# A change to a kernel

A Trainium2 kernel in Tile. Each change is traced through the code before it is run; then its result is given, and at the end why.

## The inputs

From the reference program:

~~~python
D_MODEL = 2048
BATCH = 1
SEQ = 256
DEPTH = 2
CHUNK = 64
Q_BLOCK = 128
N_A_LAYERS = DEPTH // 2
N_B_LAYERS = DEPTH - N_A_LAYERS
EPS = 1e-6
GLA_HEADS = 4
GLA_QK_DIM = D_MODEL // 2
GLA_V_DIM = D_MODEL
GLA_DK = GLA_QK_DIM // GLA_HEADS
GLA_DV = GLA_V_DIM // GLA_HEADS
GLA_GATE_RANK = 16
GLA_GATE_TAU = 16.0
GLA_IN_DIM = 2 * GLA_QK_DIM + 2 * GLA_V_DIM + GLA_GATE_RANK
SB_HEADS = 16
SB_HEAD_DIM = D_MODEL // SB_HEADS
SB_KV_HEADS = 4
SB_GROUP = SB_HEADS // SB_KV_HEADS
SB_KV_DIM = SB_KV_HEADS * SB_HEAD_DIM
D_FF = 4 * D_MODEL
kernel_name = "yoco_gla_stickbreaking_hybrid"
_first_inputs = setup_inputs
_narrow_inputs = setup_inputs
_drawn_inputs = setup_inputs
def setup_inputs(seed: int = 0) -> dict:
    key = jax.random.key(seed)
    ks = jax.random.split(key, 16)
    def nrm(k, shape, fan_in):
        return jax.random.normal(k, shape, jnp.float32) * (fan_in ** -0.5)
    def gain(k, shape):
        return 1.0 + 0.01 * jax.random.normal(k, shape, jnp.float32)
    return {
        "x": jax.random.normal(ks[0], (BATCH, SEQ, D_MODEL), jnp.float32),
        "norm1_g": gain(ks[1], (DEPTH, D_MODEL)),
        "norm2_g": gain(ks[2], (DEPTH, D_MODEL)),
        "gla_w_in": nrm(ks[3], (N_A_LAYERS, D_MODEL, GLA_IN_DIM), D_MODEL),
        "gla_w_gate_up": nrm(ks[4], (N_A_LAYERS, GLA_GATE_RANK, GLA_QK_DIM), GLA_GATE_RANK),
        "gla_b_gate": 0.1 * jax.random.normal(ks[5], (N_A_LAYERS, GLA_QK_DIM), jnp.float32),
        "gla_head_g": gain(ks[6], (N_A_LAYERS, GLA_DV)),
        "gla_w_out": nrm(ks[7], (N_A_LAYERS, GLA_V_DIM, D_MODEL), GLA_V_DIM),
        "kv_norm_g": gain(ks[8], (D_MODEL,)),
        "kv_w": nrm(ks[9], (D_MODEL, 2 * SB_KV_DIM), D_MODEL),
        "sb_w_q": nrm(ks[10], (N_B_LAYERS, D_MODEL, SB_HEADS * SB_HEAD_DIM), D_MODEL),
        "sb_w_out": nrm(ks[11], (N_B_LAYERS, SB_HEADS * SB_HEAD_DIM, D_MODEL), SB_HEADS * SB_HEAD_DIM),
        "mlp_w_up": nrm(ks[12], (DEPTH, D_MODEL, D_FF), D_MODEL),
        "mlp_w_down": nrm(ks[13], (DEPTH, D_FF, D_MODEL), D_FF),
        "final_g": gain(ks[14], (D_MODEL,)),
    }
def setup_inputs(seed=0):
    import zlib
    import numpy as np
    out = dict(_first_inputs(seed))
    spreads = {}
    factors = {'norm1_g': 4.491, 'norm2_g': 5.073, 'gla_head_g': 8.0, 'kv_norm_g': 8.0, 'final_g': 5.561}
    for name, (base, spread) in spreads.items():
        noise = np.random.default_rng([zlib.crc32(name.encode()), seed]).standard_normal(out[name].shape)
        drawn = base * np.exp(spread * noise) if base else spread * noise
        out[name] = __import__('jax').numpy.asarray(drawn.astype(out[name].dtype))
    for name, factor in factors.items():
        out[name] = (out[name] * factor).astype(out[name].dtype)
    return out
def setup_inputs(seed=0):
    out = dict(_narrow_inputs(seed))
    wider = {'norm2_g': 4.46, 'gla_head_g': 4.25, 'kv_norm_g': 9.81, 'final_g': 6.28}
    for name, times in wider.items():
        mean = out[name].mean()
        out[name] = (mean + times * (out[name] - mean)).astype(out[name].dtype)
    return out
def setup_inputs(seed=0):
    import zlib
    import numpy as np
    out = dict(_drawn_inputs(seed))
    spreads = {}
    factors = {}
    for name, (base, spread) in spreads.items():
        noise = np.random.default_rng([zlib.crc32(name.encode()), seed]).standard_normal(out[name].shape)
        drawn = base * np.exp(spread * noise) if base else spread * noise
        out[name] = __import__('jax').numpy.asarray(drawn.astype(out[name].dtype))
    for name, factor in factors.items():
        out[name] = (out[name] * factor).astype(out[name].dtype)
    return out
~~~

## The kernel

This version passes the check below. Lines that stand in the diff are not repeated here, as marked.

~~~python
import math
from contextlib import ExitStack
import concourse.bass as bass
import concourse.tile as tile
from concourse import mybir
# ... lines 6 to 12 stand in the diff
P = 128
D = 2048
KT = D // P
T = 256
NT = T // P
FF = 8192
NQ = FF // D
CH = 512
NCH = D // CH
EPS = 1e-6
GLA_H = 4
DK = 256
DV = 512
TAU = 16.0
LEVELS = (64, 32, 16, 8, 4, 2, 1)
KVH = 4
GRP = 4
HD = 128
@with_exitstack
# ... lines 32 to 37 stand in the diff
    wsp = ctx.enter_context(tc.tile_pool(name="wsp", bufs=3))
    tmp = ctx.enter_context(tc.tile_pool(name="tmp", bufs=12))
    half = ctx.enter_context(tc.tile_pool(name="half", bufs=4))
    stat = ctx.enter_context(tc.tile_pool(name="stat", bufs=3))
    psB = ctx.enter_context(tc.tile_pool(name="psB", bufs=2, space=bass.MemoryType.PSUM))
    psA = ctx.enter_context(tc.tile_pool(name="psA", bufs=4, space=bass.MemoryType.PSUM))
    psM = ctx.enter_context(tc.tile_pool(name="psM", bufs=2, space=bass.MemoryType.PSUM))
    def t512(name, dt=F32):
# ... lines 46 to 78 stand in the diff
            def low():
                PE.matmul(ps[:, 0:T], wl[:, o:o + P], act[:, kt, 0:T], start=False, stop=False)
            if first:
                high()
                low()
# ... lines 84 to 108 stand in the diff
        y = stat.tile([P, n], F32, tag=f"rs_y{n}", name="rs_y")
        z = stat.tile([P, n], F32, tag=f"rs_z{n}", name="rs_z")
        S.activation(y, u, AF.Ln)
        S.activation(y, y, AF.Exp, scale=-0.5)
        V.tensor_tensor(z, y, y, op=ALU.mult)
        V.tensor_tensor(z, z, u, op=ALU.mult)
        V.tensor_scalar(z, z, -0.5, 1.5, op0=ALU.mult, op1=ALU.add)
        V.tensor_tensor(out, y, z, op=ALU.mult)
# ... lines 117 to 169 stand in the diff
    def spread(col, out, scale):
        ps = psm("spread")
        for t in range(NT):
            dg = half.tile([P, P], F32, tag="dg", name="dg", bufs=2)
            V.tensor_scalar(dg, ident, col[:, t:t + 1], scale, op0=ALU.mult, op1=ALU.mult)
            PE.matmul(ps[:, t * P:(t + 1) * P], ones, dg, start=t == 0, stop=t == NT - 1,
                      skip_group_check=True)
        V.tensor_copy(out, ps[:, 0:T])
    def feed(c, targets):
        for j2 in range(2):
            ps = psm("tr")
            for j in range(2):
                f = c * 4 + j2 * 2 + j
                for t in range(NT):
                    PE.transpose(ps[:, j * T + t * P:j * T + (t + 1) * P], h[:, t, f * P:(f + 1) * P], ident)
            for j in range(2):
                f = c * 4 + j2 * 2 + j
                src = ps[:, j * T:(j + 1) * T]
                for act, gi in targets:
                    g = gains[:, gi, f:f + 1]
# ... lines 190 to 234 stand in the diff
        for f in range(2):
            ft = 2 * hd + f
            PE.matmul(psg[:, f * T:(f + 1) * T], wgate[:, ft * P:(ft + 1) * P], alow,
                      start=f == 0, stop=f == 1, skip_group_check=True)
        for f in range(2):
            ft = 2 * hd + f
# ... lines 241 to 313 stand in the diff
                PE.matmul(po, st[0], vv[0], start=True, stop=True)
            else:
                PE.matmul(po, sx, vv[0], start=True, stop=False)
                PE.matmul(po, st[1], vv[1], start=False, stop=True)
# ... lines 318 to 329 stand in the diff
                for t in range(NT):
                    c = (j2 * 2 + j) * P
                    PE.transpose(ps[:, j * T + t * P:j * T + (t + 1) * P], gs[t][:, c:c + P], ident)
            f = hd * 4 + j2 * 2
# ... lines 334 to 354 stand in the diff
                V.scalar_tensor_tensor(y, s, 0.0, s, op0=ALU.max, op1=ALU.mult)
# ... lines 356 to 371 stand in the diff
        r = stat.tile([P, NT], F32, tag="rstd", name=name)
        rstd_of(ssq, r)
        r2 = stat.tile([P, NT], F32, tag="rstd2", name=name + "2")
        V.tensor_tensor(r2, r, r, op=ALU.mult)
# ... lines 376 to 383 stand in the diff
        if c == 0:
# ... lines 385 to 455 stand in the diff
        if c == 0:
            fg = actp.tile([P, D], F32, tag="act", name="fg")
            nc.gpsimd.dma_start(fg, a["final_g"].partition_broadcast(P))
            holder["fg"] = fg
# ... lines 460 to 466 stand in the diff
            hc = h[:, t, c * CH:(c + 1) * CH]
            if t == 0:
                V.tensor_scalar(hc, hc, rstd[:, t:t + 1], None, op0=ALU.mult)
            else:
                S.activation(hc, hc, AF.Copy, scale=rstd[:, t:t + 1])
            nc.sync.dma_start(a["out"][t * P:(t + 1) * P, c * CH:(c + 1) * CH], hc)
def _stationary(w):
    import numpy as np
    k, f = w.shape
    return np.ascontiguousarray(
        w.reshape(k // P, P, f // P, P).transpose(2, 1, 0, 3).reshape(f // P, P, k)
    )
def _moving(w):
    import numpy as np
    k, f = w.shape
    return np.ascontiguousarray(
        w.reshape(k // 512, 4, P, f // CH, CH).transpose(3, 0, 2, 1, 4).reshape(f // CH, k // 512, P, 4 * CH)
    )
def _lay_out(i):
    import numpy as np
    r = {}
    x = np.ascontiguousarray(i["x"][0])
    r["x"] = x
    r["xT"] = np.ascontiguousarray(x.T.reshape(KT, P, T).transpose(1, 0, 2))
    w_in = i["gla_w_in"][0]
    r["w_q"] = _stationary(w_in[:, 0:1024])
# ... lines 493 to 499 stand in the diff
    r["w_out"] = _moving(i["gla_w_out"][0])
    r["w_sk"] = _stationary(i["kv_w"][:, 0:512])
    r["w_sv"] = _moving(i["kv_w"][:, 512:1024])
    r["w_sq"] = _stationary(i["sb_w_q"][0])
    r["w_so"] = _moving(i["sb_w_out"][0])
    for n in range(2):
        r[f"w_up{n}"] = _stationary(i["mlp_w_up"][n])
        r[f"w_down{n}"] = np.stack([_moving(i["mlp_w_down"][n][q * D:(q + 1) * D]) for q in range(NQ)])
    g = [i["norm1_g"][0], i["norm2_g"][0], i["kv_norm_g"], i["norm1_g"][1], i["norm2_g"][1]]
# ... lines 509 to 522 stand in the diff
    import concourse.bacc as bacc
    from concourse.bass_utils import run_bass_kernel_spmd
    nc = bacc.Bacc("TRN2", target_bir_lowering=False, num_devices=1)
    arrays, args = {}, {}
    for name, arr in _lay_out({k: np.asarray(v) for k, v in inputs.items()}).items():
        arrays[f"in_{name}"] = arr
        args[name] = nc.dram_tensor(f"in_{name}", arr.shape, mybir.dt.from_np(arr.dtype), kind="ExternalInput").ap()
    args["out"] = nc.dram_tensor("out_0", (T, D), F32, kind="ExternalOutput").ap()
    with tile.TileContext(nc) as tc:
        yoco_kernel(tc, args)
    r = run_bass_kernel_spmd(nc, [arrays], core_ids=[0])
    return r.results[0]["out_0"].reshape(1, T, D)
~~~

## The check

Each version is built for the chip and then run in the instruction-level simulator with its race detector on. The run must end, and the outputs must be finite and agree with the reference within bounds. A version can fail by a data race, a semaphore race, a deadlock, NaN or inf, wrong values, a read of memory that it has not written, or a refusal by the build. The simulator fills memory that was never written with NaN and refuses most reads of bytes that still belong to an earlier tile. Tile gives a tile its slot at its first write; tiles of one tag take their slots in the order in which the code first writes them, while other ready work may be reordered; a deadlock over slots is found when the kernel is built.

## Change 1, to the kernel above

~~~diff
--- before.py
+++ after.py
@@ -6,7 +6,7 @@
 from concourse._compat import with_exitstack
 F32 = mybir.dt.float32
 F32R = mybir.dt.float32r
-U8 = mybir.dt.uint8
+U32 = mybir.dt.uint32
 AF = mybir.ActivationFunctionType
 ALU = mybir.AluOpType
 AX = mybir.AxisListType
@@ -32,6 +32,7 @@
 def yoco_kernel(ctx: ExitStack, tc: tile.TileContext, a: dict):
     nc = tc.nc
     V, S, PE = nc.vector, nc.scalar, nc.tensor
+    S.preload_act_table_set("natural_log_exp_and_others")
     const = ctx.enter_context(tc.tile_pool(name="const", bufs=1))
     actp = ctx.enter_context(tc.tile_pool(name="actp", bufs=2))
     wraw = ctx.enter_context(tc.tile_pool(name="wraw", bufs=3))
@@ -46,33 +47,84 @@
         return tmp.tile([P, 512], dt, tag="t512", name=name)
     def t256(name):
         return half.tile([P, T], F32, tag="t256", name=name)
-    def psb(name):
-        return psB.tile([P, 512], F32, tag="psB", name=name)
-    def psa(name):
-        return psA.tile([P, 512], F32, tag="psA", name=name)
     def psm(name):
         return psM.tile([P, 512], F32, tag="psM", name=name)
     def act_tile(name, pool=None):
         return (pool or actp).tile([P, KT, 2 * T], F32R, tag="act", name=name)
-    def weight_unit(src):
-        raw = wraw.tile([P, 2048], F32, tag="raw", name="raw")
-        nc.sync.dma_start(raw, src)
-        out = []
-        for i in range(2):
-            part = raw[:, i * 1024:(i + 1) * 1024]
+    pending = []
+    given = [0]
+    def pump(n=1):
+        for _ in range(n):
+            while pending:
+                try:
+                    next(pending[0])
+                    break
+                except StopIteration:
+                    pending.pop(0)
+    def drain(n=None):
+        while pending and (n is None or given[0] - len(pending) < n):
+            pump()
+    def give(gen):
+        given[0] += 1
+        pending.append(gen)
+    def out_order(w):
+        return [w[c, i] for c in (0, 1) for i in range(3)] + [w[c, 3] for c in (0, 1)] + \
+            [w[c, i] for c in (2, 3) for i in range(4)]
+    def mlp_order(up, down):
+        r = []
+        for q in range(NQ):
+            r += [up[q * KT + f] for f in range(KT)]
+            r += [down[q, c, i] for c in range(NCH) for i in range(4)]
+        return r
+    plan = []
+    for hd in range(GLA_H):
+        plan += [a["w_q"][2 * hd], a["w_q"][2 * hd + 1], a["w_k"][2 * hd], a["w_k"][2 * hd + 1]]
+        if hd == 0:
+            plan.append(a["w_a"])
+        plan += [a["w_v"][hd, i] for i in range(4)] + [a["w_r"][hd, i] for i in range(4)]
+    plan += out_order(a["w_out"])
+    plan += mlp_order(a["w_up0"], a["w_down0"])
+    plan += [a["w_sk"][n] for n in range(KVH)] + [a["w_sv"][0, i] for i in range(4)]
+    plan += [a["w_sq"][f] for f in range(KT)]
+    plan += out_order(a["w_so"])
+    plan += mlp_order(a["w_up1"], a["w_down1"])
+    state = {"n": 0, "raw": None, "place": None}
+    ready = []
+    def prefetch():
+        i = state["n"]
+        if i == 2 * len(plan):
+            return
+        state["n"] += 1
+        if i % 2 == 0:
+            raw = wraw.tile([P, 2048], F32, tag="raw", name="raw")
+            if i < 4:
+                for j in range(2):
+                    nc.sync.dma_start(raw[:, j * 1024:(j + 1) * 1024], plan[i // 2][:, j * 1024:(j + 1) * 1024])
+            else:
+                nc.sync.dma_start(raw, plan[i // 2])
+            state["raw"] = raw
+        part = state["raw"][:, (i % 2) * 1024:(i % 2 + 1) * 1024]
+        if state["place"] is None:
             wh = wsp.tile([P, 1024], F32R, tag="wh", name="wh")
             wl = wsp.tile([P, 1024], F32R, tag="wl", name="wl")
-            S.copy(wh, part)
-            V.tensor_tensor(wl, part, wh.bitcast(F32), op=ALU.subtract)
-            out.append((wh, wl))
-        return out
-    def unit_t(src, act, name, width=P, halves=None):
-        ps = psb(name)
-        halves = weight_unit(src) if halves is None else halves
-        per = KT // len(halves)
+        else:
+            wh, wl = state["place"].pop(0)
+        S.copy(wh, part)
+        V.tensor_tensor(wl, part, wh.bitcast(F32), op=ALU.subtract)
+        ready.append((wh, wl))
+    def next_half():
+        while len(ready) < 3:
+            n = len(ready)
+            prefetch()
+            if len(ready) == n:
+                break
+        return ready.pop(0)
+    def unit_t(act, name, steps=1):
+        ps = psB.tile([P, 512], F32, tag="psB", name=name)
         for kt in range(KT):
-            wh, wl = halves[kt // per]
-            o = (kt % per) * P
+            if kt % 8 == 0:
+                wh, wl = next_half()
+            o = (kt % 8) * P
             first, last = kt == 0, kt == KT - 1
             def high():
                 PE.matmul(ps, wh[:, o:o + P], act[:, kt, :], start=first, stop=last)
@@ -84,25 +136,34 @@
             else:
                 low()
                 high()
+            if kt % 8 == 7:
+                pump(steps)
         return ps
     def joined(ps, out, rows=P):
         lo = t256("lo")
         S.copy(lo[0:rows], ps[0:rows, T:2 * T])
         V.tensor_tensor(out, ps[0:rows, 0:T], lo[0:rows], op=ALU.add)
-    def chunk_n(srcs, act, name):
-        pss = [psa(f"{name}{t}") for t in range(NT)]
-        for kg, src in enumerate(srcs):
-            parts = weight_unit(src)
-            for k4 in range(4):
-                kt = kg * 4 + k4
-                wh, wl = parts[k4 // 2]
-                o = (k4 % 2) * CH
-                for t in range(NT):
-                    xh = act[:, kt, t * P:(t + 1) * P]
-                    xl = act[:, kt, T + t * P:T + (t + 1) * P]
-                    PE.matmul(pss[t], xh, wh[:, o:o + CH], start=kt == 0, stop=False)
-                    PE.matmul(pss[t], xl, wh[:, o:o + CH], start=False, stop=False)
-                    PE.matmul(pss[t], xh, wl[:, o:o + CH], start=False, stop=kt == KT - 1)
+    def banks(name):
+        return [psA.tile([P, 512], F32, tag="psA", name=f"{name}{t}") for t in range(NT)]
+    def half_n(pss, act, kt0, part, tiles=range(NT)):
+        wh, wl = part
+        for k in range(2):
+            kt = kt0 + k
+            o = k * CH
+            for t in tiles:
+                xh = act[:, kt, t * P:(t + 1) * P]
+                xl = act[:, kt, T + t * P:T + (t + 1) * P]
+                PE.matmul(pss[t], xh, wh[:, o:o + CH], start=kt == 0, stop=False)
+                PE.matmul(pss[t], xl, wh[:, o:o + CH], start=False, stop=False)
+                PE.matmul(pss[t], xh, wl[:, o:o + CH], start=False, stop=kt == KT - 1)
+    def unit_n(pss, act, kg, steps=1):
+        for i in range(2):
+            half_n(pss, act, 4 * kg + 2 * i, next_half())
+            pump(steps)
+    def chunk_n(act, name):
+        pss = banks(name)
+        for kg in range(4):
+            unit_n(pss, act, kg)
         return pss
     def rsqrt(u, out):
         n = u.shape[1]
@@ -117,53 +178,59 @@
     ident = const.tile([P, P], F32, name="ident")
     ones = const.tile([P, P], F32, name="ones")
     upper = const.tile([P, P], F32, name="upper")
-    smask = const.tile([P, P], F32, name="smask")
+    sbias = const.tile([P, P], F32, name="sbias")
     gains = const.tile([P, 5, KT], F32, name="gains")
     bgate = const.tile([P, 8], F32, name="bgate")
     gla = ExitStack()
     glap = gla.enter_context(tc.tile_pool(name="glap", bufs=1))
-    long = gla.enter_context(tc.tile_pool(name="long", bufs=11))
-    lmask = glap.tile([P, 8 * P], U8, name="lmask")
+    lmask = glap.tile([P, len(LEVELS) * 64], F32, name="lmask")
     wgate = glap.tile([16, 1024], F32, name="wgate")
     headg = glap.tile([P, DV], F32, name="headg")
-    scanm = glap.tile([P, 2 * T], U8, name="scanm")
+    scanm = glap.tile([P, 2 * T], F32, name="scanm")
     alow = glap.tile([16, T], F32, name="alow")
-    def g512(name):
-        return long.tile([P, 512], F32, tag="g512", name=name)
+    def g512(kind, bufs, name):
+        return glap.tile([P, 512], F32, tag=kind, name=name, bufs=bufs)
     h = const.tile([P, NT, D], F32, name="h")
     G_N1A, G_N2A, G_KV, G_N1B, G_N2B = range(5)
-    nc.gpsimd.dma_start(gains, a["gains"])
+    nc.scalar.dma_start(gains, a["gains"])
     xg = act_tile("xg")
-    for i in range(2):
-        xr = wraw.tile([P, 8, T], F32, tag="raw", name="xr")
-        for j in range(2):
-            nc.scalar.dma_start(xr[:, 4 * j:4 * j + 4], a["xT"][:, 8 * i + 4 * j:8 * i + 4 * j + 4])
-        for k in range(8):
-            kt = 8 * i + k
-            g = gains[:, G_N1A, kt:kt + 1]
-            S.activation(xg[:, kt, 0:T], xr[:, k], AF.Copy, scale=g)
-            V.scalar_tensor_tensor(xg[:, kt, T:2 * T], xr[:, k], g, xg[:, kt, 0:T].bitcast(F32),
-                                   op0=ALU.mult, op1=ALU.subtract)
+    xr = actp.tile([P, KT, T], F32, tag="act", name="xr")
+    for j in range(4):
+        nc.scalar.dma_start(xr[:, 4 * j:4 * j + 4], a["xT"][:, 4 * j:4 * j + 4])
+    def split_in(kt):
+        g = gains[:, G_N1A, kt:kt + 1]
+        hi = xg[:, kt, 0:T]
+        if kt % 4 == 1:
+            V.tensor_scalar(hi, xr[:, kt], g, None, op0=ALU.mult)
+        elif kt % 4 == 3:
+            nc.gpsimd.tensor_scalar(hi, xr[:, kt], g, None, op0=ALU.mult)
+        else:
+            S.activation(hi, xr[:, kt], AF.Copy, scale=g)
+        V.scalar_tensor_tensor(xg[:, kt, T:2 * T], xr[:, kt], g, hi.bitcast(F32), op0=ALU.mult, op1=ALU.subtract)
+    prefetch()
+    for kt in range(8):
+        split_in(kt)
+    prefetch()
+    for kt in range(8, KT):
+        split_in(kt)
     for t in range(NT):
-        nc.gpsimd.dma_start(h[:, t], a["x"][t * P:(t + 1) * P])
+        nc.scalar.dma_start(h[:, t], a["x"][t * P:(t + 1) * P])
+    V.memset(ones, 1.0)
+    V.memset(scanm, 1.0)
+    V.memset(scanm.rearrange("p (a t) -> p a t", t=P)[:, :, 0:1], 0.0)
     nc.gpsimd.dma_start(ident, a["ident"])
-    nc.gpsimd.dma_start(ones, a["ones"])
     nc.gpsimd.dma_start(wgate, a["w_gate"])
     nc.gpsimd.dma_start(bgate, a["b_gate"])
-    mraw = wraw.tile([P, 12 * P], F32, tag="raw", name="mraw")
-    nc.gpsimd.dma_start(mraw[:, 0:8 * P], a["lmask"])
-    nc.gpsimd.dma_start(mraw[:, 8 * P:12 * P], a["scanm"])
-    nc.gpsimd.tensor_copy(lmask, mraw[:, 0:8 * P])
-    nc.gpsimd.tensor_copy(scanm, mraw[:, 8 * P:12 * P])
+    nc.gpsimd.dma_start(lmask, a["lmask"])
     nc.gpsimd.dma_start(headg, a["head_g"].partition_broadcast(P))
     nc.gpsimd.dma_start(upper, a["upper"])
-    nc.gpsimd.dma_start(smask, a["smask"])
-    def squares(ssq, c):
-        for t in range(NT):
+    nc.gpsimd.dma_start(sbias, a["sbias"])
+    def squares(ssq, c, tiles=range(NT)):
+        for t in tiles:
             junk = t512("junk")
             S.activation(junk, h[:, t, c * CH:(c + 1) * CH], AF.Square, accum_out=ssq[:, t, c:c + 1])
-    def rstd_of(ssq, out):
-        u = stat.tile([P, NT], F32, tag="u", name="u")
+    def rstd_of(ssq, out, n=NT):
+        u = stat.tile([P, n], F32, tag=f"u{n}", name="u")
         V.reduce_sum(u, ssq, axis=AX.X)
         V.tensor_scalar(u, u, 1.0 / D, EPS, op0=ALU.mult, op1=ALU.add)
         rsqrt(u, out)
@@ -190,45 +257,23 @@
                     S.activation(act[:, f, 0:T], src, AF.Copy, scale=g)
                     V.scalar_tensor_tensor(act[:, f, T:2 * T], src, g, act[:, f, 0:T].bitcast(F32),
                                            op0=ALU.mult, op1=ALU.subtract)
-    ssq0 = stat.tile([P, NT, NCH], F32, tag="ssq", name="ssq0")
-    for c in range(NCH):
-        squares(ssq0, c)
     rstd0 = stat.tile([P, NT], F32, tag="rstd", name="rstd0")
-    rstd_of(ssq0, rstd0)
+    nrstd0 = stat.tile([P, NT], F32, tag="nrstd", name="nrstd0")
     rq2 = stat.tile([P, NT], F32, tag="rq2", name="rq2")
-    V.tensor_tensor(rq2, rstd0, rstd0, op=ALU.mult)
-    nrstd0 = stat.tile([P, NT], F32, tag="nrstd", name="nrstd0")
-    V.tensor_scalar(nrstd0, rstd0, -1.0, None, op0=ALU.mult)
     rbc0 = const.tile([P, T], F32, tag="rbc", name="rbc0")
-    spread(rstd0, rbc0, 1.0)
+    def first_rstd():
+        ssq0 = stat.tile([P, NT, NCH], F32, tag="ssq", name="ssq0")
+        for c in range(NCH):
+            squares(ssq0, c)
+            yield
+        rstd_of(ssq0, rstd0)
+        V.tensor_tensor(rq2, rstd0, rstd0, op=ALU.mult)
+        V.tensor_scalar(nrstd0, rstd0, -1.0, None, op0=ALU.mult)
+        yield
+        spread(rstd0, rbc0, 1.0)
     oT = act_tile("oT")
-    for hd in range(GLA_H):
-        qT = g512("qT").rearrange("p (f t) -> p f t", f=2)
-        kT = g512("kT").rearrange("p (f t) -> p f t", f=2)
-        for dst, src in ((qT, a["w_q"]), (kT, a["w_k"])):
-            for f in range(2):
-                ps = unit_t(src[2 * hd + f], xg, "qk")
-                joined(ps, dst[:, f])
-        if hd == 0:
-            raw = wraw.tile([P, 256], F32, tag="raw", name="rawa")
-            nc.sync.dma_start(raw, a["w_a"])
-            halves = []
-            for i in range(2):
-                part = raw[:, i * 128:(i + 1) * 128].rearrange("p (k c) -> p k c", c=16)
-                wh = wsp.tile([P, 1024], F32R, tag="wh", name="wha")
-                wl = wsp.tile([P, 1024], F32R, tag="wl", name="wla")
-                nc.gpsimd.memset(wh.bitcast(F32), 0.0)
-                nc.gpsimd.memset(wl.bitcast(F32), 0.0)
-                whv = wh.rearrange("p (k c) -> p k c", c=P)[:, :, 0:16]
-                wlv = wl.rearrange("p (k c) -> p k c", c=P)[:, :, 0:16]
-                S.copy(whv, part)
-                V.tensor_tensor(wlv, part, whv.bitcast(F32), op=ALU.subtract)
-                halves.append((wh, wl))
-            ps = unit_t(None, xg, "alow", halves=halves)
-            araw = t256("araw")
-            joined(ps, araw[0:16], rows=16)
-            V.tensor_tensor(alow, araw[0:16], rbc0[0:16], op=ALU.mult)
-        cum = g512("cum")
+    def scores(hd, qT, kT, st, sx):
+        cum = g512("cum", 2, "cum")
         ab = t512("ab")
         mn = t512("mn")
         psg = psm("gate")
@@ -241,73 +286,66 @@
             sl = slice(f * T, (f + 1) * T)
             S.activation(ab[:, sl], psg[:, sl], AF.Abs, bias=bgate[:, ft:ft + 1])
             V.tensor_scalar(mn[:, sl], psg[:, sl], bgate[:, ft:ft + 1], 0.0, op0=ALU.add, op1=ALU.min)
+        yield
         S.activation(ab, ab, AF.Exp, scale=-1.0)
         S.activation(ab, ab, AF.Ln, bias=1.0)
         V.tensor_tensor(mn, mn, ab, op=ALU.subtract)
+        yield
         V.tensor_tensor_scan(cum, scanm, mn, 0.0, op0=ALU.mult, op1=ALU.add)
+        yield
         cumv = cum.rearrange("p (f t) -> p f t", f=2)
-        def gram(ps, col, lhs, rhs, first, last):
-            for f in range(2):
-                PE.matmul(ps[:, col * P:(col + 1) * P], lhs(f), rhs(f),
-                          start=first and f == 0, stop=last and f == 1, skip_group_check=True)
         e = t512("e0").rearrange("p (f t) -> p f t", f=2)
         V.tensor_tensor(e[:, :, 0:P], cumv[:, :, P - 1:P].broadcast_to([P, 2, P]), cumv[:, :, 0:P], op=ALU.subtract)
         V.tensor_copy(e[:, :, P:T], cumv[:, :, P:T])
         S.activation(e, e, AF.Exp, scale=1.0 / TAU)
         V.tensor_tensor(e[:, :, 0:P], e[:, :, 0:P], kT[:, :, 0:P], op=ALU.mult)
         V.tensor_tensor(e[:, :, P:T], e[:, :, P:T], qT[:, :, P:T], op=ALU.mult)
+        yield
         psx = psm("cross")
-        gram(psx, 0, lambda f: e[:, f, 0:P], lambda f: e[:, f, P:T], True, True)
-        sx = half.tile([P, P], F32, tag="sx", name="sx", bufs=2)
-        S.copy(sx, psx[:, 0:P])
-        st = [half.tile([P, P], F32, tag=f"st{t}", name=f"st{t}", bufs=2) for t in range(NT)]
-        acc = [t512(f"acc{t}") for t in range(NT)]
-        for g in range(2):
-            pst = [psa(f"sc{t}") for t in range(NT)]
-            for i in range(4):
-                lv = 4 * g + i
-                if lv < len(LEVELS):
-                    s = LEVELS[lv]
-                    e = t512("e")
-                    ev = e.rearrange("p (a w s) -> p a w s", w=2, s=s)
-                    cv = cum.rearrange("p (a w s) -> p a w s", w=2, s=s)
-                    qv = qT.rearrange("p f t -> p (f t)").rearrange("p (a w s) -> p a w s", w=2, s=s)
-                    kv = kT.rearrange("p f t -> p (f t)").rearrange("p (a w s) -> p a w s", w=2, s=s)
-                    ref = cv[:, :, 0, s - 1:s].broadcast_to([P, 256 // s, s])
-                    V.tensor_tensor(ev[:, :, 0], ref, cv[:, :, 0], op=ALU.subtract)
-                    V.tensor_tensor(ev[:, :, 1], cv[:, :, 1], ref, op=ALU.subtract)
-                    S.activation(e, e, AF.Exp, scale=1.0 / TAU)
-                    V.tensor_tensor(ev[:, :, 0], ev[:, :, 0], kv[:, :, 0], op=ALU.mult)
-                    V.tensor_tensor(ev[:, :, 1], ev[:, :, 1], qv[:, :, 1], op=ALU.mult)
-                    e3 = e.rearrange("p (f t) -> p f t", f=2)
-                    lhs = rhs = lambda f, t: e3[:, f, t * P:(t + 1) * P]
+        for i in range(3):
+            for f in range(2):
+                if i < 2:
+                    lhs, rhs = kT[:, f, i * P:(i + 1) * P], qT[:, f, i * P:(i + 1) * P]
                 else:
-                    lhs = lambda f, t: kT[:, f, t * P:(t + 1) * P]
-                    rhs = lambda f, t: qT[:, f, t * P:(t + 1) * P]
-                for t in range(NT):
-                    gram(pst[t], i, lambda f: lhs(f, t), lambda f: rhs(f, t), i == 0, i == 3)
+                    lhs, rhs = e[:, f, 0:P], e[:, f, P:T]
+                PE.matmul(psx[:, i * P:(i + 1) * P], lhs, rhs, start=i == 0 and f == 0, stop=i == 2 and f == 1,
+                          skip_group_check=True)
+        for t in range(NT):
+            V.tensor_tensor(st[t], psx[:, t * P:(t + 1) * P], ident, op=ALU.mult)
+        S.copy(sx, psx[:, 2 * P:3 * P])
+        yield
+        for lv, s in enumerate(LEVELS):
+            if lv % 4 == 0:
+                ps = psm("lev").rearrange("p (l t c) -> p l t c", l=4, t=NT)
+            n = min(4, len(LEVELS) - lv // 4 * 4)
+            e = t512("e")
+            ev = e.rearrange("p (a w s) -> p a w s", w=2, s=s)
+            cv = cum.rearrange("p (a w s) -> p a w s", w=2, s=s)
+            qv = qT.rearrange("p f t -> p (f t)").rearrange("p (a w s) -> p a w s", w=2, s=s)
+            kv = kT.rearrange("p f t -> p (f t)").rearrange("p (a w s) -> p a w s", w=2, s=s)
+            ref = cv[:, :, 0, s - 1:s].broadcast_to([P, 256 // s, s])
+            V.tensor_tensor(ev[:, :, 0], ref, cv[:, :, 0], op=ALU.subtract)
+            V.tensor_tensor(ev[:, :, 1], cv[:, :, 1], ref, op=ALU.subtract)
+            S.activation(e, e, AF.Exp, scale=1.0 / TAU)
+            V.tensor_tensor(ev[:, :, 0], ev[:, :, 0], kv[:, :, 0], op=ALU.mult)
+            V.tensor_tensor(ev[:, :, 1], ev[:, :, 1], qv[:, :, 1], op=ALU.mult)
             for t in range(NT):
-                if g == 0:
-                    V.tensor_tensor(acc[t], pst[t], lmask[:, 0:512], op=ALU.mult)
-                else:
-                    m2 = t512("m2")
-                    V.tensor_tensor(m2, pst[t], lmask[:, 512:1024], op=ALU.mult)
-                    V.tensor_tensor(acc[t], acc[t], m2, op=ALU.add)
-                    V.tensor_tensor(acc[t][:, 0:256], acc[t][:, 0:256], acc[t][:, 256:512], op=ALU.add)
-                    V.tensor_tensor(st[t], acc[t][:, 0:128], acc[t][:, 128:256], op=ALU.add)
-        ps = chunk_n([a["w_v"][hd, i] for i in range(4)], xg, "v")
-        vv = [g512(f"v{t}") for t in range(NT)]
-        for t in range(NT):
-            V.tensor_scalar(vv[t], ps[t], rq2[:, t:t + 1], DK ** -0.5, op0=ALU.mult, op1=ALU.mult)
-        ps = chunk_n([a["w_r"][hd, i] for i in range(4)], xg, "r")
-        gs = [g512(f"gs{t}") for t in range(NT)]
-        for t in range(NT):
-            sg = t512("sg")
-            S.activation(sg, ps[t], AF.Exp, scale=nrstd0[:, t:t + 1])
-            V.tensor_scalar(sg, sg, 1.0, None, op0=ALU.add)
-            V.reciprocal(sg, sg)
-            V.scalar_tensor_tensor(gs[t], ps[t], rstd0[:, t:t + 1], headg, op0=ALU.mult, op1=ALU.mult)
-            V.tensor_tensor(gs[t], gs[t], sg, op=ALU.mult)
+                for f in range(2):
+                    et = e[:, f * T + t * P:f * T + (t + 1) * P]
+                    PE.matmul(ps[:, lv % 4, t], et, et.rearrange("p (a w s) -> p a w s", w=2, s=s)[:, :, 1],
+                              start=lv % 4 == 0 and t == 0 and f == 0, stop=lv % 4 == n - 1 and t == 1 and f == 1,
+                              skip_group_check=True)
+            yield
+            if lv % 4 == n - 1:
+                for l in range(n):
+                    r = LEVELS[lv - n + 1 + l]
+                    m = lmask[:, (lv - n + 1 + l) * 64:(lv - n + 2 + l) * 64].bitcast(U32)
+                    for t in range(NT):
+                        V.copy_predicated(st[t].rearrange("p (a w s) -> p a w s", w=2, s=r)[:, :, 1],
+                                          m.rearrange("p (a s) -> p a s", s=r),
+                                          ps[:, l, t].rearrange("p (a s) -> p a s", s=r))
+                yield
+    def outputs(hd, st, sx, vv, gs):
         for t in range(NT):
             po = psm("o")
             if t == 0:
@@ -318,12 +356,14 @@
             junk = t512("junk")
             so = stat.tile([P, 1], F32, tag="so", name="so")
             S.activation(junk, po, AF.Square, accum_out=so)
+            yield
             V.tensor_scalar(so, so, rstd0[:, t:t + 1], 1.0 / DV, op0=ALU.mult, op1=ALU.mult)
             V.tensor_scalar(so, so, rstd0[:, t:t + 1], EPS, op0=ALU.mult, op1=ALU.add)
             fo = stat.tile([P, 1], F32, tag="fo", name="fo")
             rsqrt(so, fo)
             V.tensor_tensor(fo, fo, rstd0[:, t:t + 1], op=ALU.mult)
             V.scalar_tensor_tensor(gs[t], po, fo, gs[t], op0=ALU.mult, op1=ALU.mult)
+            yield
         for j2 in range(2):
             ps = psm("otr")
             for j in range(2):
@@ -334,21 +374,64 @@
             pv = ps.rearrange("p (j t) -> p j t", j=2)
             S.copy(oT[:, f:f + 2, 0:T], pv)
             V.tensor_tensor(oT[:, f:f + 2, T:2 * T], pv, oT[:, f:f + 2, 0:T].bitcast(F32), op=ALU.subtract)
-    gla.close()
-    actc = ctx.enter_context(tc.tile_pool(name="actc", bufs=1))
-    def out_proj(w, act, targets, ssq):
-        for c in range(NCH):
-            ps = chunk_n([w[c, i] for i in range(4)], act, "op")
+            yield
+    give(first_rstd())
+    for hd in range(GLA_H):
+        qT = g512("qk", 4, "qT").rearrange("p (f t) -> p f t", f=2)
+        kT = g512("qk", 4, "kT").rearrange("p (f t) -> p f t", f=2)
+        for dst in (qT, kT):
+            for f in range(2):
+                joined(unit_t(xg, "qk"), dst[:, f])
+        if hd == 0:
+            ps = unit_t(xg, "alow")
+            drain()
+            araw = t256("araw")
+            joined(ps, araw[0:16], rows=16)
+            V.tensor_tensor(alow, araw[0:16], rbc0[0:16], op=ALU.mult)
+        st = [half.tile([P, P], F32, tag=f"st{t}", name=f"st{t}", bufs=2) for t in range(NT)]
+        sx = half.tile([P, P], F32, tag="sx", name="sx", bufs=2)
+        give(scores(hd, qT, kT, st, sx))
+        ps = chunk_n(xg, "v")
+        vv = [g512("vv", 2, f"v{t}") for t in range(NT)]
+        for t in range(NT):
+            V.tensor_scalar(vv[t], ps[t], rq2[:, t:t + 1], DK ** -0.5, op0=ALU.mult, op1=ALU.mult)
+        ps = chunk_n(xg, "r")
+        gs = [g512("gs", 3, f"gs{t}") for t in range(NT)]
+        for t in range(NT):
+            m = t512("m")
+            l = t512("l")
+            S.activation(m, ps[t], AF.Relu, scale=nrstd0[:, t:t + 1])
+            S.activation(l, ps[t], AF.Abs, scale=rstd0[:, t:t + 1])
+            S.activation(l, l, AF.Exp, scale=-1.0)
+            S.activation(l, l, AF.Ln, bias=1.0)
+            V.tensor_tensor(l, l, m, op=ALU.add)
+            S.activation(l, l, AF.Exp, scale=-1.0)
+            V.scalar_tensor_tensor(gs[t], ps[t], rstd0[:, t:t + 1], headg, op0=ALU.mult, op1=ALU.mult)
+            V.tensor_tensor(gs[t], gs[t], l, op=ALU.mult)
+        give(outputs(hd, st, sx, vv, gs))
+    def out_proj(act, targets, ssq):
+        def finish(c, ps):
             for t in range(NT):
                 hc = h[:, t, c * CH:(c + 1) * CH]
                 V.tensor_tensor(hc, ps[t], hc, op=ALU.add)
             feed(c, targets)
             squares(ssq, c)
-    def mlp(w_up, w_down, act, rstd2, targets, ssq, after=None):
+        first = [banks("op") for _ in range(2)]
+        for pss in first:
+            for kg in range(3):
+                drain(given[0] - 3 + kg)
+                unit_n(pss, act, kg, 2)
+        drain()
+        for c, pss in enumerate(first):
+            unit_n(pss, act, 3)
+            finish(c, pss)
+        for c in range(2, NCH):
+            finish(c, chunk_n(act, "op"))
+    def mlp(act, rstd2, ssq, after, last=None):
         for q in range(NQ):
             hT = act_tile("hT", actc if q % 2 else actp)
             for f in range(KT):
-                ps = unit_t(w_up[q * KT + f], act, "up")
+                ps = unit_t(act, "up")
                 s = t256("s")
                 joined(ps, s)
                 y = t256("y")
@@ -356,16 +439,16 @@
                 S.copy(hT[:, f, 0:T], y)
                 V.tensor_tensor(hT[:, f, T:2 * T], y, hT[:, f, 0:T].bitcast(F32), op=ALU.subtract)
             for c in range(NCH):
-                ps = chunk_n([w_down[q, c, i] for i in range(4)], hT, "dn")
+                if q == NQ - 1 and c == NCH - 1 and last is not None:
+                    last(hT)
+                    return
+                ps = chunk_n(hT, "dn")
                 for t in range(NT):
                     hc = h[:, t, c * CH:(c + 1) * CH]
                     V.scalar_tensor_tensor(hc, ps[t], rstd2[:, t:t + 1], hc, op0=ALU.mult, op1=ALU.add)
                 if q == NQ - 1:
                     squares(ssq, c)
-                    if after is not None:
-                        after(c)
-                    else:
-                        feed(c, targets)
+                    after(c)
     def stats(name):
         return stat.tile([P, NT, NCH], F32, tag="ssq", name=name)
     def squared_rstd(ssq, name):
@@ -376,8 +459,10 @@
         return r, r2
     ssq = stats("ssq1")
     xm = act_tile("xm")
-    out_proj(a["w_out"], oT, [(xm, G_N2A)], ssq)
+    out_proj(oT, [(xm, G_N2A)], ssq)
     _, r2 = squared_rstd(ssq, "rstd1")
+    gla.close()
+    actc = ctx.enter_context(tc.tile_pool(name="actc", bufs=1))
     ssq = stats("ssq2")
     holder = {}
     def feed_attention(c):
@@ -385,71 +470,77 @@
             holder["kv"] = act_tile("xkv")
             holder["q"] = act_tile("xq")
         feed(c, [(holder["kv"], G_KV), (holder["q"], G_N1B)])
-    mlp(a["w_up0"], a["w_down0"], xm, r2, None, ssq, after=feed_attention)
+    mlp(xm, r2, ssq, feed_attention)
     xkv, xq = holder["kv"], holder["q"]
     rstd, _ = squared_rstd(ssq, "rstd2")
     rbc = const.tile([P, T], F32, tag="rbc", name="rbc1")
     spread(rstd, rbc, HD ** -0.5)
     kTs = []
     for n in range(KVH):
-        ps = unit_t(a["w_sk"][n], xkv, "sk")
         kn = const.tile([P, T], F32, name=f"kn{n}")
-        joined(ps, kn)
+        joined(unit_t(xkv, "sk"), kn)
         kTs.append(kn)
-    ps = chunk_n([a["w_sv"][0, i] for i in range(4)], xkv, "sv")
+    ps = chunk_n(xkv, "sv")
     vs = [const.tile([P, 512], F32, name=f"vs{t}") for t in range(NT)]
     for t in range(NT):
         V.tensor_scalar(vs[t], ps[t], rstd[:, t:t + 1], None, op0=ALU.mult)
     oT2 = act_tile("oT2", actc)
-    mask4 = smask.rearrange("p (o t) -> p o t", o=1).broadcast_to([P, GRP, P])
+    bias4 = sbias.rearrange("p (o t) -> p o t", o=1).broadcast_to([P, GRP, P])
+    def sticks(n, qs):
+        for qt in range(NT):
+            ws = []
+            prev = None
+            for kt in range(qt, -1, -1):
+                pz = psm("z")
+                PE.matmul(pz, kTs[n][:, kt * P:(kt + 1) * P], qs[qt], start=True, stop=True)
+                rk = rstd[:, kt:kt + 1]
+                z = t512("z")
+                if kt == qt:
+                    V.scalar_tensor_tensor(z.rearrange("p (g t) -> p g t", g=GRP),
+                                           pz.rearrange("p (g t) -> p g t", g=GRP), rk, bias4,
+                                           op0=ALU.mult, op1=ALU.add)
+                else:
+                    S.activation(z, pz, AF.Copy, scale=rk)
+                yield
+                ab = t512("ab")
+                sp = t512("sp")
+                S.activation(ab, z, AF.Abs)
+                S.activation(ab, ab, AF.Exp, scale=-1.0)
+                S.activation(ab, ab, AF.Ln, bias=1.0)
+                S.activation(sp, z, AF.Relu)
+                V.tensor_tensor(sp, sp, ab, op=ALU.add)
+                yield
+                pt = psm("tail")
+                PE.matmul(pt, upper, sp, start=True, stop=prev is None)
+                if prev is not None:
+                    PE.matmul(pt, ones, prev, start=False, stop=True)
+                V.tensor_tensor(z, z, pt, op=ALU.subtract)
+                S.activation(z, z, AF.Exp)
+                ws.append((kt, z))
+                prev = sp
+                yield
+            po = psm("ao")
+            for i, (kt, w) in enumerate(ws):
+                PE.matmul(po, vs[kt][:, n * HD:(n + 1) * HD], w, start=i == 0, stop=i == len(ws) - 1)
+            pv = po.rearrange("p (g t) -> p g t", g=GRP)
+            dst = oT2[:, n * GRP:(n + 1) * GRP, qt * P:(qt + 1) * P]
+            S.copy(dst, pv)
+            V.tensor_tensor(oT2[:, n * GRP:(n + 1) * GRP, T + qt * P:T + (qt + 1) * P], pv, dst.bitcast(F32),
+                            op=ALU.subtract)
+            yield
     for n in range(KVH):
         qs = [t512(f"q{t}") for t in range(NT)]
         for g in range(GRP):
-            ps = unit_t(a["w_sq"][n * GRP + g], xq, "sq")
+            ps = unit_t(xq, "sq", 2)
             s = t256("s")
             joined(ps, s)
             for t in range(NT):
                 V.tensor_tensor(qs[t][:, g * P:(g + 1) * P], s[:, t * P:(t + 1) * P],
                                 rbc[:, t * P:(t + 1) * P], op=ALU.mult)
-        for qt in range(NT):
-            po = psa("ao")
-            prev = None
-            for kt in range(qt, -1, -1):
-                diag = kt == qt
-                pz = psm("z")
-                PE.matmul(pz, kTs[n][:, kt * P:(kt + 1) * P], qs[qt], start=True, stop=True)
-                rk = rstd[:, kt:kt + 1]
-                ab = t512("zab")
-                sp = t512("zsp")
-                w = t512("zw")
-                S.activation(ab, pz, AF.Abs, scale=rk)
-                V.tensor_scalar(sp, pz, rk, 0.0, op0=ALU.mult, op1=ALU.max)
-                S.activation(ab, ab, AF.Exp, scale=-1.0)
-                S.activation(ab, ab, AF.Ln, bias=1.0)
-                V.tensor_tensor(sp, sp, ab, op=ALU.add)
-                V.scalar_tensor_tensor(w, pz, rk, sp, op0=ALU.mult, op1=ALU.subtract)
-                if diag:
-                    s3 = sp.rearrange("p (g t) -> p g t", g=GRP)
-                    V.tensor_tensor(s3, s3, mask4, op=ALU.mult)
-                pt = psm("tail")
-                PE.matmul(pt, upper, sp, start=True, stop=prev is None)
-                if prev is not None:
-                    PE.matmul(pt, ones, prev, start=False, stop=True)
-                V.tensor_tensor(w, w, pt, op=ALU.subtract)
-                S.activation(w, w, AF.Exp)
-                if diag:
-                    w3 = w.rearrange("p (g t) -> p g t", g=GRP)
-                    V.tensor_tensor(w3, w3, mask4, op=ALU.mult)
-                PE.matmul(po, vs[kt][:, n * HD:(n + 1) * HD], w, start=diag, stop=kt == 0)
-                prev = sp
-            pv = po.rearrange("p (g t) -> p g t", g=GRP)
-            dst = oT2[:, n * GRP:(n + 1) * GRP, qt * P:(qt + 1) * P]
-            S.copy(dst, pv)
-            V.tensor_tensor(oT2[:, n * GRP:(n + 1) * GRP, T + qt * P:T + (qt + 1) * P], pv, dst.bitcast(F32),
-                            op=ALU.subtract)
+        give(sticks(n, qs))
     ssq = stats("ssq3")
     xm2 = act_tile("xm2")
-    out_proj(a["w_so"], oT2, [(xm2, G_N2B)], ssq)
+    out_proj(oT2, [(xm2, G_N2B)], ssq)
     _, r2 = squared_rstd(ssq, "rstd3")
     ssq = stats("ssq4")
     def scale_out(c):
@@ -460,7 +551,7 @@
         for t in range(NT):
             hc = h[:, t, c * CH:(c + 1) * CH]
             V.tensor_tensor(hc, hc, holder["fg"][:, c * CH:(c + 1) * CH], op=ALU.mult)
-    mlp(a["w_up1"], a["w_down1"], xm2, r2, None, ssq, after=scale_out)
+    mlp(xm2, r2, ssq, scale_out)
     rstd, _ = squared_rstd(ssq, "rstd4")
     for c in range(NCH):
         for t in range(NT):
@@ -493,7 +584,9 @@
     r["w_k"] = _stationary(w_in[:, 1024:2048])
     r["w_v"] = _moving(w_in[:, 2048:4096])
     r["w_r"] = _moving(w_in[:, 4096:6144])
-    r["w_a"] = np.ascontiguousarray(w_in[:, 6144:6160].reshape(KT, P, 16).transpose(1, 0, 2).reshape(P, KT * 16))
+    wide = np.zeros((D, P), np.float32)
+    wide[:, 0:16] = w_in[:, 6144:6160]
+    r["w_a"] = _stationary(wide)[0]
     r["w_gate"] = np.ascontiguousarray(i["gla_w_gate_up"][0])
     r["b_gate"] = np.ascontiguousarray(i["gla_b_gate"][0].reshape(8, P).T)
     r["head_g"] = np.ascontiguousarray(i["gla_head_g"][0])
@@ -509,14 +602,15 @@
     r["gains"] = np.ascontiguousarray(np.stack(g).reshape(5, KT, P).transpose(2, 0, 1))
     r["final_g"] = np.ascontiguousarray(i["final_g"])
     r["ident"] = np.eye(P, dtype=np.float32)
-    r["ones"] = np.ones((P, P), np.float32)
     at = np.arange(P)
     j, q = at[:, None], at[None, :]
-    r["upper"] = (j > q).astype(np.float32)
-    r["smask"] = (j < q).astype(np.float32)
-    lm = [(j // (2 * s) == q // (2 * s)) & (j // s % 2 == 0) & (q // s % 2 == 1) for s in LEVELS] + [j == q]
+    r["upper"] = (j >= q).astype(np.float32)
+    r["sbias"] = np.where(j < q, 0.0, -1e30).astype(np.float32)
+    lm = []
+    for s in LEVELS:
+        second = at[at // s % 2 == 1][None, :]
+        lm.append((j // (2 * s) == second // (2 * s)) & (j // s % 2 == 0))
     r["lmask"] = np.concatenate(lm, 1).astype(np.float32)
-    r["scanm"] = np.broadcast_to((np.arange(2 * T) % P != 0).astype(np.float32), (P, 2 * T)).copy()
     return r
 def kernel(**inputs):
     import numpy as np
~~~

### Trace

1. Hunks, in order.
   - `U8` becomes `U32`.
   - An activation table is preloaded.
   - `weight_unit` becomes a `plan` plus `prefetch`/`next_half` over tags `raw`, `wh`, `wl`. The generator queue `pending` gets `pump`, `drain`, `give`.
   - `chunk_n` is split into `banks`, `half_n`, `unit_n` (tag `psA`).
   - `smask` becomes `sbias`; `lmask` and `scanm` become F32; pool `long` becomes four tags in `glap`.
   - `xr` moves to tag `act`; `split_in` uses ACT, DVE and GpSimd.
   - `scores`, `outputs`, `first_rstd`, `sticks` are generators; the levels use `copy_predicated`.
   - `out_proj` is reordered, `gla.close()` moves later, and `w_a`, `upper` and `lmask` change on the host.

2. Does the plan match consumption? Head 0 uses q, q, k, k, w_a, four w_v and four w_r; the loop calls `unit_t` four times, `unit_t(xg, "alow")`, then two `chunk_n`. Later heads omit w_a. `out_order` gives (0,0..2), (1,0..2), (0,3), (1,3), then c=2 and 3. `out_proj` runs kg 0..2 for both of `first`, then kg 3 of each, then the rest. `mlp_order` gives 16 up and 16 down units per q. Then come 4 sk, 4 sv, 16 sq. They agree one for one. w_a is `_stationary(wide)[0]`, [128, 2048], with zero columns above 16, so rows 0..15 hold the gate.

3. Weight slots. `wh` has 3 slots. The first two prefetches fill halves 0 and 1, and the first `next_half` fills half 2 and pops half 0. The next call has two ready and writes half 3, which takes half 0's slot; half 0's eight k-tiles of matmuls were emitted already. At the tail, `len(ready) == n` breaks. A raw tile serves halves i and i+1 and spans at most two calls; three slots suffice. No cycle arises.

4. `act` slots: two in `actp`. xg, then xr, are written first. oT takes xr's slot after `split_in` has read it; xm takes xg's after the last w_r. In the first mlp, hT at q=2 sits in `actp` and at q=3 in `actc`, so at q=3, c=0, xm and hT(q=2) are finished and xkv and xq fit. xm2 takes xkv's slot, and fg later has a free one.

5. Space in bytes per partition. const: four 512, 320, 32, 16384, 1024, 4096, 4096 = 28000. actp 65536; wraw, wsp, tmp 24576 each = 73728; half 4096+1024+1024+2048 = 8192. glap: 1792+4096+2048+2048+1024 = 11008, plus 11 tiles of 2048 = 22528, so 33536. Sum 208992. The stat tags, about twelve at 3 × 32, add 1152: 210144 against about 212,800. It fits by about 2,700. Later actc (32768) replaces glap. PSUM is 2+4+2 = 8 banks.

6. Can a generator be emitted too late, so that a slot waits on code not yet written? In head 0's q/k units, 8 pumps finish `first_rstd` (5 yields), so it is done before `rbc0` is read and `drain()` finds nothing left. `scores` yields 5 + 7 + 2 = 14 times; the v and r chunks pump 16. `outputs` yields 6 times; the next q/k units pump 8. So outputs(hd) is fully emitted before vv(hd+1) or the second gs(hd+1) is written, with 2 and 3 slots. qk has 4 slots for two heads. No slot deadlock here.

7. `sticks` yields 4 + 7 = 11 times; the next n's four units pump 2 × 2 × 4 = 16. Live `t512`: qs of two n's = 4, plus z twice, sp twice, ab = 9 of 12. For psM, only `pending[0]` runs at a time, and `feed` is called after `drain()`. A `lev` bank held over yields has no other generator beside it, so two slots do.

8. Does `out_proj` read oT before it is written? In the first call, given is 9. `drain(6)` finishes through scores 2, so outputs 0 and 1 are done and kg 0 is head 0. `drain(7)` finishes outputs 2, so kg 1 and, after `drain(8)`, kg 2 (head 2) are written. kg 3 follows the full `drain()`. In the second call given is 13: `drain(10)`, `drain(11)`, `drain(12)` finish sticks 0, 1 and 2 just before their kg. `gla.close()` now follows all uses of glap tiles. Every read has its writer emitted ahead.

9. PSUM flags. In `psx`, only i=0, f=0 starts. As the Trainium skill's PSUM page states, that clears the bank's bits; i=1 and i=2 at f=0 overwrite, and f=1 adds. `lev` starts at lv%4==0, t=0, f=0, and stops at lv 3 and at lv 6 (n=3). Columns are disjoint, 4×2×64 = 512. DVE and ACT both read psx, one bank, and Tile serializes same-bank pairs of two engines within a tensor.

10. Level values. e holds k·exp(ref−cum) in first halves and q·exp(cum−ref) in second halves. cum falls within each 128 segment (`scanm` zero at multiples of 128), so both exponents are at most 0, and the unmasked junk products stay finite. Each pair j<q differs first at one level only, so replacing equals adding. st is written over all 128 columns by the `ident` product before any predicated copy. For s=64 the shapes are [P,1,64]; for s=1, [P,64,1] in output, mask and data. Host columns `at[at // s % 2 == 1]` have the same (a s) order. The data is the only PSUM input, the mask is 1.0 bits viewed as U32, nonzero.

11. Matmul operand: `ps[:, lv % 4, t]` is [P,64] while the moving slice is [P,64//s,s]. Element counts agree and the partition is dim 0; whether the builder compares ranks is not printed. `preload_act_table_set` is likewise only named. GpSimd's `tensor_scalar` reads and writes SBUF only, legal; its F32R output is read back through `hi.bitcast(F32)`, so the low half absorbs the rounding the write makes.

12. Stick-breaking. z = pz·rk + bias. A masked entry of −1e30 gives exp 0, ln 1 = 0, relu 0, so sp = 0, and exp(−1e30 − pt) = 0. For open entries the inclusive `upper` (j >= q) subtracts own softplus, giving log sigmoid minus later terms, as before. `ones` adds the whole later tile. No inf is formed.

13. Gate: l = ln(1+exp(−|x|)) + relu(−x), and exp(−l) is sigmoid(x), with nrstd0 and rstd0 as scales. `ones` and `scanm` are memset and `ident`, `lmask`, `sbias` loaded before their readers.

14. Weighing: no step ends in a fault. The riskiest new access is oT read by `unit_n` while later generators are unfinished, closed by `drain(given[0] - 3 + kg)`. Residual doubt lies in the builder's acceptance of the strided moving operand and the new calls. The forecast is a pass.

Verdict before the run: it passes the check (chance of passing: 82 in 100).

### Result

The version passed the check.

## Why change 1 passed

A near version read memory that it had not written, or went out of bounds:

~~~text
RuntimeError: Attempt to read data for sbuf tensor oT2_9539 (id: 1443) accessed memory that's potentially conflicting with
  - hT_7687 (line 53, id: 1166)
~~~

From that version to this one (the hunks that bear on the fault; 3 others are left out):

~~~diff
--- before.py
+++ after.py
@@ -53,4 +53,5 @@
         return (pool or actp).tile([P, KT, 2 * T], F32R, tag="act", name=name)
     pending = []
+    given = [0]
     def pump(n=1):
         for _ in range(n):
@@ -61,7 +62,10 @@
                 except StopIteration:
                     pending.pop(0)
-    def drain():
-        while pending:
+    def drain(n=None):
+        while pending and (n is None or given[0] - len(pending) < n):
             pump()
+    def give(gen):
+        given[0] += 1
+        pending.append(gen)
     def out_order(w):
         return [w[c, i] for c in (0, 1) for i in range(3)] + [w[c, 3] for c in (0, 1)] + \
@@ -116,5 +120,5 @@
                 break
         return ready.pop(0)
-    def unit_t(act, name):
+    def unit_t(act, name, steps=1):
         ps = psB.tile([P, 512], F32, tag="psB", name=name)
         for kt in range(KT):
@@ -134,5 +138,5 @@
                 high()
             if kt % 8 == 7:
-                pump()
+                pump(steps)
         return ps
     def joined(ps, out, rows=P):
@@ -153,8 +157,8 @@
                 PE.matmul(pss[t], xl, wh[:, o:o + CH], start=False, stop=False)
                 PE.matmul(pss[t], xh, wl[:, o:o + CH], start=False, stop=kt == KT - 1)
-    def unit_n(pss, act, kg):
+    def unit_n(pss, act, kg, steps=1):
         for i in range(2):
             half_n(pss, act, 4 * kg + 2 * i, next_half())
-            pump()
+            pump(steps)
     def chunk_n(act, name):
         pss = banks(name)
@@ -416,5 +420,6 @@
         for pss in first:
             for kg in range(3):
-                unit_n(pss, act, kg)
+                drain(given[0] - 3 + kg)
+                unit_n(pss, act, kg, 2)
         drain()
         for c, pss in enumerate(first):
@@ -527,5 +532,5 @@
         qs = [t512(f"q{t}") for t in range(NT)]
         for g in range(GRP):
-            ps = unit_t(xq, "sq")
+            ps = unit_t(xq, "sq", 2)
             s = t256("s")
             joined(ps, s)
@@ -533,5 +538,5 @@
                 V.tensor_tensor(qs[t][:, g * P:(g + 1) * P], s[:, t * P:(t + 1) * P],
                                 rbc[:, t * P:(t + 1) * P], op=ALU.mult)
-        pending.append(sticks(n, qs))
+        give(sticks(n, qs))
     ssq = stats("ssq3")
     xm2 = act_tile("xm2")
~~~

The easiest place to break is `oT2`, which `out_proj` reads while `sticks` generators may still be unwritten. The rule, from the message and the code: a read must stand after the write that fills its bytes.

The near version pumped once per half. `sticks` yields 4 + 7 = 11 times, but four units gave 8 pumps. After the last projections, sticks 0 and 1 had finished their yields and sticks 2 stood at 2. kg 0 and kg 1 added four pumps, so sticks 2 stood at 6 when kg 2 read `act[:, 8, ...]`. Its qt 0 columns were written; its qt 1 columns were not. Those bytes lay in the `actc` slot that an `hT` had held, which fits the message's pair `oT2_9539` and `hT_7687`. By these counts the kg 2 read for the first pair of banks is the only one ahead of its write; the message itself names the tiles, not the reading line.

Two edits cure it. `unit_t(xq, "sq", 2)` gives 16 pumps, which finish the previous head's `sticks` within the next head's units. `drain(given[0] - 3 + kg)` then guarantees it: with 13 given it demands 10, 11 and 12 finished, the last being sticks 2 before kg 2. The full `drain()` covers kg 3. The first `out_proj` was already safe in the near version: only outputs 3 was pending there.

On a chip. No chip run of this version is shown, and a pass in the simulator leaves that open.

The trace in hindsight. Step 8 decided it: it follows the `oT` read and the `drain` counts through both calls (in the second the tile is `oT2`), and the near run confirms that risk. Its demanded counts (6, 7, 8 of 9; 10, 11, 12 of 13) recount correctly.

Step 8 is false in "finish sticks 0, 1 and 2 just before their kg": 16 pumps against 11 yields finish each of them during the next head's units, so those drains find nothing left. The same holds for "`drain(6)` finishes through scores 2", whose 14 yields the 16 pumps of head 2's v and r chunks had finished, and for "`drain(7)` finishes outputs 2": the 8 pumps of head 3's q/k units had finished its 6 yields.

Step 11's doubts, the strided moving operand and `preload_act_table_set`, rested on unseen builder behaviour; the pass settles both for the build and the simulator. The space sum of 210144 bytes also recounts. Step 4 reverses an order in "xg, then xr, are written first": the DMAs write `xr` before `split_in` first writes `xg`; two slots are free at that point, so its conclusion stands.

To carry over. When a kernel's work is interleaved through generators, count yields against pumps up to each consumer, and check that a drain before each partial read forces the generator that writes those bytes to finish.
